# A change to a kernel

A Trainium2 kernel in Tile. Each change is traced through the code before it is run; then its result is given, and at the end why.

## The inputs

From the reference program:

~~~python
D_MODEL = 1024
BATCH = 1
SEQ = 1024
DEPTH = 1
HEAD_DIM = 64
D_A = D_MODEL // 4
D_B = 3 * D_MODEL // 8
D_C = 3 * D_MODEL // 8
D_MIX = D_A + D_B + D_C
N_HEADS_A = D_A // HEAD_DIM
N_BLOCKS_B = D_B // HEAD_DIM
N_HEADS_C = D_C // HEAD_DIM
CHUNK = 128
CONV_B = 4
LRU_C = 8.0
LORA_W = 64
LORA_A = 64
LORA_G = 128
D_FF = 2816
CONV_FF = 3
N_MOD = 6
EPS = 1e-6
LN_EPS = 1e-5
GN_EPS = 64e-5
P_A = 2 * D_A
P_B = 2 * D_B
P_C = 3 * D_C + LORA_W + LORA_A + LORA_G
P_IN = P_A + P_B + P_C
_first_inputs = first_inputs
_narrow_inputs = first_inputs
CHUNK_2 = 64
D_MIX_2 = D_MODEL
S5_WIDTH = D_MIX_2 // 2
S5_GROUP = 16
S5_GROUPS = S5_WIDTH // S5_GROUP
S5_STATE = 64
S5_DT_MIN = 0.001
S5_DT_MAX = 0.1
RET_WIDTH = D_MIX_2 - S5_WIDTH
RET_HEADS = 4
RET_DV = RET_WIDTH // RET_HEADS
RET_DK = RET_DV // 2
D_IN = S5_WIDTH + 2 * RET_HEADS * RET_DK + 2 * RET_WIDTH
CONV_W = 3
ROPE_BASE = 10000.0
DEEPNORM_ALPHA = (2.0 * DEPTH) ** 0.25
DEEPNORM_BETA = (8.0 * DEPTH) ** -0.25
def setup_inputs(seed=0):
    out = dict(first_inputs(seed))
    for name, value in second_inputs(seed + 1).items():
        if name != "x":
            out[name + "_2"] = value
    return out
def setup_inputs(seed=0):
    import zlib
    import numpy as np
    out = dict(_drawn_inputs(seed))
    spreads = {}
    factors = {'rwkv_k_k': 2.694, 's5_lambda_re_2': 3.237, 's5_glu_b_2': 8.0, 's5_out_gain_2': 4.303}
    for name, (base, spread) in spreads.items():
        noise = np.random.default_rng([zlib.crc32(name.encode()), seed]).standard_normal(out[name].shape)
        drawn = base * np.exp(spread * noise) if base else spread * noise
        out[name] = __import__('jax').numpy.asarray(drawn.astype(out[name].dtype))
    for name, factor in factors.items():
        out[name] = (out[name] * factor).astype(out[name].dtype)
    return out
~~~

## The kernel

This version passes the check below. Parts that the changes do not touch are left out, as marked.

~~~python
import math
from contextlib import ExitStack
import numpy as np
import concourse.bass as bass
from concourse import mybir
F32 = mybir.dt.float32
F32R = mybir.dt.float32r
AF = mybir.ActivationFunctionType
ALU = mybir.AluOpType
PSUM = bass.MemoryType.PSUM
DRAM = bass.MemoryType.DRAM
P = 128
D = 1024
S = 1024
T = 512
KT = 8
FF = 22
GROUPS = [4, 4, 4, 4, 4, 2]
EPS = 1e-6
LN_EPS = 1e-5
GN_EPS = 64e-5
DECAY = -math.exp(-0.5)
ALPHA = 2.0 ** 0.25
_PAR = [
# ... lines 25 to 29 left out
    ("s5_d_2", 4), ("s5_glu_b_2", 4), ("s5_out_gain_2", 4), ("ret_gn_gain_2", 4),
    ("ln1_g_2", 8), ("ln1_b_2", 8), ("ffn_conv_w_2", 66), ("ffn_conv_b_2", 22),
    ("ln2_g_2", 8), ("ln2_b_2", 8),
]
PAR = {}
# ... lines 35 to 38 left out
NPAR = _o
def _constants():
# ... lines 41 to 44 left out
    def put(name, a):
        off[name] = (sum(c.shape[1] for c in cols), a.shape[1])
        cols.append(np.ascontiguousarray(a.astype(f)))
    put("ident", np.eye(P))
    head = (i[:, None] // 64) == (i[None, :] // 64)
    put("ones", np.ones((P, P)))
    put("hones", head * 1.0)
    put("center", np.eye(P) - head / 64.0)
# ... lines 53 to 66 left out
    put("causal", (i[:, None] <= i[None, :]) * 1.0)
    sm = np.ones((P, 64))
    sm[:, 0] = 0.0
    put("scanm", sm)
# ... lines 71 to 73 left out
def _retention():
    f = np.float64
    g = np.log1p(-(2.0 ** (-5.0 - np.arange(4, dtype=f))))
    s, t = np.arange(P)[:, None, None], np.arange(P)[None, None, :]
    keep = (s // 64) <= (t // 64)
    mask = np.where(keep, np.exp(np.abs(t - s) * g[None, :, None]), 0.0) / 8
    gh = np.repeat(g, 32)
    xi = np.exp((np.arange(P)[None, :] + 1.0) * gh[:, None])
    zeta = np.exp((127.0 - np.arange(P))[:, None] * gh[None, :]) / 8
    return np.concatenate([mask.reshape(P, 512), xi, zeta, np.exp(128.0 * gh)[:, None]], 1).astype(np.float32)
def _rope():
    f = np.float32
    fr = np.power(f(10000.0), -np.arange(32, dtype=f) / f(32)).astype(f)
    a = (np.arange(S, dtype=f)[None, :] * np.tile(fr, 4)[:, None]).astype(f)
    return np.stack([np.cos(a), np.sin(a)]).astype(f)
RETC = _retention()
ROPE = _rope()
CONST, COFF = _constants()
def _fm(v):
    return np.ascontiguousarray(np.asarray(v).reshape(-1, P).T)
def _wtiles(w, order):
    k = w.shape[0] // P
    t = w.reshape(k, P, w.shape[1] // P, P).transpose(2, 1, 0, 3)
    return np.ascontiguousarray(t[order]).reshape(len(order), P, k * P)
def _down(w):
    out = []
    a = 0
    for gs in GROUPS:
        fw = 1024 // gs
        blk = w[a * P:(a + gs) * P].reshape(gs, P, D // fw, fw).transpose(2, 1, 0, 3)
        out.append(blk.reshape(D // fw, P, 1024))
        a += gs
    return np.ascontiguousarray(np.concatenate(out, 0))
WIN_C = [19, 20, 13, 14, 15, 10, 16, 11, 17, 12, 18]
WIN_U = [0, 1]
WIN_B = [4, 5, 6, 7, 8, 9]
def layout(inp):
    g = {k: np.asarray(v) for k, v in inp.items()}
    A = {}
# ... lines 113 to 121 left out
    A["w_mod"] = np.ascontiguousarray(g["w_mod"][0])
    w = g["w_in"][0]
    A["w_in"] = _wtiles(w, WIN_C + WIN_U + WIN_B)
    A["w_inv"] = np.ascontiguousarray(
        w[:, 256:512].reshape(2, 4, P, 256).transpose(0, 2, 1, 3)).reshape(2, P, 1024)
# ... lines 127 to 166 left out
class K:
    def __init__(self, tc, A, ctx, dbg=None):
        self.tc, self.nc, self.A, self.ctx = tc, tc.nc, A, ctx
        self.dbgs = dbg or {}
        pool = lambda name, bufs=1, **k: ctx.enter_context(tc.tile_pool(name=name, bufs=bufs, **k))
        self.cst = pool("cst")
        self.xp = pool("xp", 10)
        self.ap = pool("ap", 32)
        self.wp = pool("wp", 3)
        self.gp = pool("gp", 5)
        self.mp = pool("mp", 8)
        self.dp = pool("dp", space=DRAM)
# ... lines 179 to 181 left out
        self.par_t = self.cst.tile([P, NPAR], F32, name="par")
        self.con_t = self.cst.tile([P, CONST.shape[1]], F32, name="con")
# ... lines 184 to 186 left out
    def par(self, name, j=0, n=1):
        o, k = PAR[name]
        return self.par_t[:, o + j:o + j + n]
    def con(self, name):
        o, k = COFF[name]
        return self.con_t[:, o:o + k]
    def small(self, n, name):
        return self.cst.tile([P, n], F32, name=name, tag=name)
    def m2(self, name="m2", w=512, dt=F32):
        return self.mp.tile([P, 520], dt, name=name, tag="m2")[:, 0:w]
    def m4(self, name="m4"):
        return self.mp.tile([P, 1024], F32, name=name, tag="m4", bufs=6)
    def mt(self, w, name, bufs=2):
        return self.mp.tile([P, w], F32, name=name, tag=name, bufs=bufs)
    def x4(self, n, w=512):
        return self.mp.tile([P, 520], F32, name=f"x4{n}", tag=f"x4{n}", bufs=1)[:, 0:w]
    def ps(self, name="px"):
        return self.px.tile([P, 512], F32, name=name, tag="px")
    def pmm(self, name="pm"):
        return self.pm.tile([P, 512], F32, name=name, tag="pm")
    def dram(self, shape, name):
        return self.dp.tile(shape, F32, name=name, tag=name)
    def dbg(self, name, ap):
        if name in self.dbgs:
            self.nc.sync.dma_start(self.dbgs[name], ap)
    def unit(self, src):
        nc = self.nc
        raw = self.wp.tile([P, 1024], F32, name="wr", tag="wr", bufs=2)
        nc.sync.dma_start(raw, src)
        h = self.wp.tile([P, 1024], F32R, name="wh", tag="wh")
        l = self.wp.tile([P, 1024], F32R, name="wl", tag="wl")
        nc.scalar.copy(h, raw)
        nc.vector.tensor_sub(l, raw, h.bitcast(F32))
        return h, l
    def split(self, src):
        nc = self.nc
        h = self.ap.tile([P, T], F32R, name="ah", tag="a")
        l = self.ap.tile([P, T], F32R, name="al", tag="a")
        nc.scalar.copy(h, src)
        nc.vector.tensor_sub(l, src, h.bitcast(F32))
        return h, l
    def mm3(self, ps, w, x, start, stop):
        mm = self.nc.tensor.matmul
        mm(ps, w[1], x[0], start=start, stop=False)
        mm(ps, w[0], x[1], start=False, stop=False)
        mm(ps, w[0], x[0], start=False, stop=stop)
    def gemm(self, u, xs, ps=None):
        ps = self.pmm() if ps is None else ps
        n = len(xs)
        for k, x in enumerate(xs):
            sl = slice(k * P, k * P + P)
            self.mm3(ps, (u[0][:, sl], u[1][:, sl]), x, k == 0, k == n - 1)
        return ps
    def rstd(self, sq, eps, n=1024.0):
        nc = self.nc
        ps = self.ps("st")
        for b in range(4):
            nc.tensor.matmul(ps[:, b:b + 1], sq[:, b * P:b * P + P], self.con("ones")[:, 0:1], start=True, stop=True)
        r = self.mt(4, "rs")
        nc.vector.tensor_scalar(r, ps[:, 0:4], 1.0 / n, eps, op0=ALU.mult, op1=ALU.add)
        nc.scalar.sqrt(r, r)
        nc.vector.reciprocal(r, r)
        dg = self.gp.tile([P, T], F32, name="dg", tag="cv")
        for b in range(4):
            nc.vector.tensor_scalar(dg[:, b * P:b * P + P], self.con("ident"), r[:, b:b + 1], None, op0=ALU.mult)
        pb = self.ps("rb")
        nc.tensor.matmul(pb, self.con("ones"), dg, start=True, stop=True)
        rb = self.gp.tile([P, T], F32, name="rb", tag="rb", bufs=1)
        nc.scalar.copy(rb, pb)
        return rb
    def sumsq(self, tiles):
        nc = self.nc
        acc = self.gp.tile([P, T], F32, name="sq", tag="sq", bufs=1)
        for k, x in enumerate(tiles):
            if k == 0:
                nc.scalar.square(acc, x)
            else:
                t = self.gp.tile([P, T], F32, name="sqt", tag="cv")
                nc.scalar.square(t, x)
                nc.vector.tensor_add(acc, acc, t)
        return acc
    def norm_mod(self, tiles, G, SH):
        nc = self.nc
        rb = self.rstd(self.sumsq(tiles), EPS)
        out = []
        for k, x in enumerate(tiles):
            t = self.gp.tile([P, T], F32, name="nt", tag="cv")
            nc.vector.scalar_tensor_tensor(t, x, G[:, k:k + 1], rb, op0=ALU.mult, op1=ALU.mult)
            h = self.ap.tile([P, T], F32R, name="ah", tag="a")
            l = self.ap.tile([P, T], F32R, name="al", tag="a")
            nc.scalar.activation(h, t, AF.Identity, bias=SH[:, k:k + 1])
            nc.vector.scalar_tensor_tensor(l, t, SH[:, k:k + 1], h.bitcast(F32), op0=ALU.add, op1=ALU.subtract)
            out.append((h, l))
        return out
    def mod_init(self):
        nc = self.nc
        self.cact = self.small(8, "cact")
        nc.scalar.activation(self.cact, self.par("c", 0, 8), AF.Silu)
        self.mod = self.small(48, "mod")
    def mod_chunk(self, m, eng):
        nc = self.nc
        acc = self.m4("macc")
        for k in range(KT):
            raw = self.wp.tile([P, 1024], F32, name="wm", tag="wr", bufs=2)
            nc.sync.dma_start(raw, self.A["w_mod"][k * P:k * P + P, m * 1024:(m + 1) * 1024])
            c = self.cact[:, k:k + 1]
            if k == 0:
                nc.vector.tensor_scalar(acc, raw, c, None, op0=ALU.mult)
            else:
                nc.vector.scalar_tensor_tensor(acc, raw, c, acc, op0=ALU.mult, op1=ALU.add)
            yield
        ps = self.ps("mod")
        for f in range(8):
            nc.tensor.matmul(ps[:, f:f + 1], acc[:, f * P:f * P + P], self.con("ones")[:, 0:1], start=True, stop=True)
        nc.vector.tensor_add(self.mod[:, m * 8:m * 8 + 8], ps[:, 0:8], self.par("b_mod", m * 8, 8))
        yield
    def gain(self, norm, sc, name):
        g = self.small(8, name)
        self.nc.vector.scalar_tensor_tensor(g, self.mod[:, sc * 8:sc * 8 + 8], 1.0, self.par(norm, 0, 8), op0=ALU.add, op1=ALU.mult)
        return g
    def consts1(self):
        nc, A = self.nc, self.A
        ld = lambda name, w: (lambda t: (nc.sync.dma_start(t, A[name]), t)[1])(self.cst.tile([P, w], F32, name=name, tag=name))
        self.sguw = ld("sgu_w", 512)
        self.sgub = ld("sgu_b", 256)
        self.gates = ld("gates", 768)
        self.lora = ld("lora", 768)
        w4 = self.sguw.rearrange("p (h t) -> p h t", h=4)
        nc.vector.tensor_mul(w4, w4, self.con("causal").unsqueeze(1).to_broadcast((P, 4, P)))
        for q in range(2):
            ps = self.ps("rsw")
            for h in range(2):
                nc.tensor.matmul(ps[64 * h:64 * h + 64, 0:P], self.con("ones")[:, 0:64], w4[:, 2 * q + h, :], start=True, stop=True)
            nc.vector.scalar_tensor_tensor(self.sgub[:, q * P:q * P + P], ps[:, 0:P], self.par("sgu_ln_b", q),
                                           self.sgub[:, q * P:q * P + P], op0=ALU.mult, op1=ALU.add)
        self.mu1 = self.small(11, "mu1")
        nc.vector.tensor_scalar(self.mu1, self.par("rwkv_mu", 0, 11), -1.0, 1.0, op0=ALU.mult, op1=ALU.add)
        self.ka1 = self.small(3, "ka1")
        nc.vector.tensor_scalar(self.ka1, self.par("rwkv_k_a", 0, 3), -1.0, 1.0, op0=ALU.mult, op1=ALU.add)
        lam = self.par("lru_lambda", 0, 3)
        a = self.small(3, "spa")
        nc.scalar.activation(a, lam, AF.Abs)
        nc.scalar.activation(a, a, AF.Exp, scale=-1.0)
        nc.scalar.activation(a, a, AF.Ln, bias=1.0)
        b = self.small(3, "spb")
        nc.vector.tensor_scalar(b, lam, -1.0, 0.0, op0=ALU.mult, op1=ALU.max)
        self.sp8 = self.small(3, "sp8")
        nc.vector.tensor_add(a, a, b)
        nc.vector.tensor_scalar(self.sp8, a, 8.0, None, op0=ALU.mult)
        self.sp8n = self.small(3, "sp8n")
        nc.vector.tensor_scalar(self.sp8n, a, -8.0, None, op0=ALU.mult)
        self.tail_c = self.small(11, "tail_c")
        self.tail_x = self.small(9, "tail_x")
        self.h_lru = self.small(3, "h_lru")
        self.state = [self.small(64, f"st{j}") for j in range(3)]
        for j in range(3):
            nc.vector.memset(self.state[j], 0.0)
        self.ttf = [self.small(512, f"ttf{n}") for n in range(2)]
        for n in range(2):
            nc.gpsimd.memset(self.ttf[n], 0.0)
        self.tails = {}
    def conv(self, ps, taps, bias, tail, half, out):
        nc = self.nc
        n = len(taps)
        nc.scalar.activation(out, ps, AF.Identity, bias=bias, scale=taps[0])
        for d in range(1, n):
            nc.vector.scalar_tensor_tensor(out[:, d:], ps[:, :T - d], taps[d], out[:, d:], op0=ALU.mult, op1=ALU.add)
            if half:
                nc.vector.scalar_tensor_tensor(out[:, 0:d], tail[:, n - 1 - d:n - 1], taps[d], out[:, 0:d], op0=ALU.mult, op1=ALU.add)
        if not half:
            nc.scalar.copy(tail, ps[:, T - n + 1:T])
    def w_in(self, half, hs):
        nc, A = self.nc, self.A
        pd = self.dram([22, P, T], f"p{half}")
        self.pd = getattr(self, "pd", {})
        self.pd[half] = pd
        for i, tl in enumerate(WIN_C):
            ps = self.gemm(self.unit(A["w_in"][i]), hs)
            o = self.gp.tile([P, T], F32, name="pc", tag="cv")
            j = tl - 10
            nc.scalar.activation(o, ps, AF.Copy, scale=self.mu1[:, j:j + 1])
            mu = self.par("rwkv_mu", j)
            nc.vector.scalar_tensor_tensor(o[:, 1:], ps[:, :T - 1], mu, o[:, 1:], op0=ALU.mult, op1=ALU.add)
            if half:
                nc.vector.scalar_tensor_tensor(o[:, 0:1], self.tail_c[:, j:j + 1], mu, o[:, 0:1], op0=ALU.mult, op1=ALU.add)
            else:
                nc.scalar.copy(self.tail_c[:, j:j + 1], ps[:, T - 1:T])
            nc.sync.dma_start(pd[j], o)
            yield
        uv = [self.unit(A["w_inv"][n]) for n in range(2)]
        for b2 in range(2):
            ps = self.pmm()
            for b in range(2):
                sl = slice((2 * b2 + b) * P, (2 * b2 + b + 1) * P)
                for k in range(KT):
                    u, kk = uv[k // 4], k % 4
                    x = (hs[k][0][:, sl], hs[k][1][:, sl])
                    w = (u[0][:, kk * 256:kk * 256 + 256], u[1][:, kk * 256:kk * 256 + 256])
                    o = ps[:, b * 256:b * 256 + 256]
                    nc.tensor.matmul(o, x[1], w[0], start=k == 0, stop=False)
                    nc.tensor.matmul(o, x[0], w[1], start=False, stop=False)
                    nc.tensor.matmul(o, x[0], w[0], start=False, stop=k == KT - 1)
            v = self.gp.tile([P, T], F32, name="pv", tag="cv")
            nc.scalar.activation(v, ps, AF.Gelu_apprx_tanh)
            nc.sync.dma_start(pd[13 + b2], v)
            yield
        for n in range(2):
            ps = self.gemm(self.unit(A["w_in"][11 + n]), hs)
            u = self.gp.tile([P, T], F32, name="pu", tag="cv")
            nc.scalar.activation(u, ps, AF.Gelu_apprx_tanh)
            nc.sync.dma_start(pd[11 + n], u)
            yield
        for n in range(6):
            ps = self.gemm(self.unit(A["w_in"][13 + n]), hs)
            o = self.gp.tile([P, T], F32, name="pb", tag="cv")
            if n < 3:
                taps = [self.par("lru_conv_w", 3 * (3 - d) + n) for d in range(4)]
                self.conv(ps, taps, self.par("lru_conv_b", n), self.tail_x[:, 3 * n:3 * n + 3], half, o)
            else:
                nc.scalar.activation(o, ps, AF.Gelu_apprx_tanh)
            nc.sync.dma_start(pd[15 + n], o)
            yield
    def take(self, half, j, name="pt"):
        t = self.m2(name)
        self.nc.sync.dma_start(t, self.pd[half][j])
        return t
    def sgu(self, half, put):
        nc = self.nc
        w4 = self.sguw.rearrange("p (h t) -> p h t", h=4)
        vs = []
        for b2 in range(2):
            v = self.take(half, 13 + b2, "sv")
            vv = v.rearrange("p (b d) -> p b d", b=2)
            for b in range(2):
                st = self.mt(6, "bst")
                mv = self.mt(2, "bmv")
                nc.vector.bn_stats(st, vv[:, b])
                nc.vector.bn_aggr(mv, st)
                rr = self.mt(1, "brs")
                nc.vector.tensor_scalar(rr, mv[:, 1:2], LN_EPS, None, op0=ALU.add)
                nc.scalar.sqrt(rr, rr)
                nc.vector.reciprocal(rr, rr)
                nc.vector.tensor_scalar(vv[:, b], vv[:, b], mv[:, 0:1], rr, op0=ALU.subtract, op1=ALU.mult)
            vs.append(vv)
            yield
        for q in range(2):
            u = self.take(half, 11 + q, "su")
            ps = self.ps("sg")
            for n in range(4):
                for h in range(2):
                    hd = 2 * q + h
                    nc.tensor.matmul(ps[64 * h:64 * h + 64, n * P:n * P + P], vs[n // 2][:, n % 2, hd * 64:hd * 64 + 64],
                                     w4[:, hd, :], start=True, stop=True)
            t = self.m2("st")
            t3, p3 = (a.rearrange("p (n t) -> p n t", n=4) for a in (t, ps))
            nc.vector.scalar_tensor_tensor(t3, p3, self.par("sgu_ln_g", q),
                                           self.sgub[:, q * P:q * P + P].unsqueeze(1).to_broadcast((P, 4, P)),
                                           op0=ALU.mult, op1=ALU.add)
            nc.vector.tensor_mul(t, t, u)
            put(q, t)
            yield
    def lru(self, half, put):
        nc = self.nc
        for j in range(3):
            xr = self.take(half, 15 + j, "xr")
            g = []
            for n, bn in enumerate(("lru_b_a", "lru_b_x")):
                ps = self.ps("lg")
                nc.tensor.matmul(ps, self.gates[:, (3 * n + j) * P:(3 * n + j + 1) * P], xr, start=True, stop=True)
                t = self.m2("lgt")
                nc.scalar.activation(t, ps, AF.Sigmoid, bias=self.par(bn, j))
                g.append(t)
            r, i = g
            nc.vector.tensor_mul(i, i, xr)
            a = xr
            nc.scalar.activation(a, r, AF.Exp, scale=self.sp8n[:, j:j + 1])
            nc.scalar.activation(r, r, AF.Tanh, scale=self.sp8[:, j:j + 1])
            a2 = self.m2("a2")
            nc.scalar.square(a2, a)
            nc.vector.scalar_tensor_tensor(r, a2, 1.0, r, op0=ALU.add, op1=ALU.mult)
            nc.scalar.sqrt(r, r)
            nc.vector.tensor_mul(i, i, r)
            h = a2
            nc.vector.tensor_tensor_scan(h, a, i, self.h_lru[:, j:j + 1] if half else 0.0, op0=ALU.mult, op1=ALU.add)
            if not half:
                nc.vector.tensor_copy(self.h_lru[:, j:j + 1], h[:, T - 1:T])
            yg = self.take(half, 18 + j, "yg")
            nc.vector.tensor_mul(h, h, yg)
            put(2 + j, h)
            yield
    def rwkv(self, half, put):
        nc = self.nc
        mm = nc.tensor.matmul
        CH = 8
# ... lines 481 to 488 left out
        for j in range(3):
# ... lines 490 to 524 left out
            AR, BK = self.m4("AR"), self.m4("BK")
# ... lines 526 to 530 left out
            E = cm.rearrange("p (c e t) -> p c e t", c=4, e=2)
# ... lines 532 to 550 left out
            BT, UV, RX = self.m4("BT"), self.m4("UV"), self.m4("RX")
# ... lines 552 to 573 left out
            M = []
# ... lines 575 to 598 left out
            def nt(h, c, q):
                s, b = (0, q) if q < 2 else (1, q - 2)
                o = (64 if s == 0 else 0) + 32 * b
                return M[h][32 * q:32 * q + 32, c, s, o:o + 32]
            blocks = [(h, c) for h in range(2) for c in range(4)]
            TT = self.m2("TT")
# ... lines 605 to 613 left out
            X = self.mt(256, "X", 2)
# ... lines 615 to 627 left out
            for lv in range(1, 5):
# ... lines 629 to 634 left out
                X = self.mt(256, "X", 2)
# ... lines 636 to 648 left out
            F = self.ttf[j % 2]
# ... lines 650 to 656 left out
            for u, (h, c) in enumerate(blocks):
                for s in range(2):
                    q = 2 * s
                    o = 32 if s else 96
                    mm(pn[32 * q + 32:32 * q + 64, 0, u], M[h][32 * q:32 * q + 32, c, s, o:o + 32], TTv[32 * q:32 * q + 32, u, 0],
                       start=True, stop=True, tile_position=(32 * q, 32 * q + 32))
            X = self.mt(256, "X", 2)
# ... lines 664 to 675 left out
            W = self.m2("W")
# ... lines 677 to 689 left out
            MR = self.m4("MR")
            MR5 = MR.rearrange("p (c s n k) -> p c s n k", c=4, s=2, n=2)
            for s in range(2):
# ... lines 693 to 695 left out
                for c in range(4):
                    for h in range(2):
                        hs_ = slice(64 * h, 64 * h + 64)
                        mm(p4[hs_, c, 0], W3[rs, 4 * h + c], BT4[rs, c, s, 64 * h:64 * h + 64], start=True, stop=True)
                        mm(p4[hs_, c, 1], W3[rs, 4 * h + c], M[h][rs, c, s, 64 * s:64 * s + 64], start=True, stop=True)
                nc.vector.tensor_sub(MR5[:, :, s, 0], self.con("id64").unsqueeze(1).to_broadcast((P, 4, 64)), p4[:, :, 0])
                nc.vector.tensor_sub(MR5[:, :, s, 1], A4[:, :, 3 * s], p4[:, :, 1])
            yield
            SC = self.m2("SC")
            S3 = SC.rearrange("p (c v) -> p c v", c=CH)
            nc.vector.tensor_scalar(S3[:, 0], self.state[j], ef[:, CH:CH + 1], None, op0=ALU.mult)
            for ch in range(CH):
                c, s = ch // 2, 1 - ch % 2
                ps = self.ps("sc")
                for h in range(2):
# ... lines 711 to 713 left out
                    mm(ps[hs_, 0:64], MR5[hs_, c, s, 0], S3[hs_, ch], start=False, stop=True)
                dst = S3[:, ch + 1] if ch < CH - 1 else self.state[j]
                nc.vector.tensor_scalar(dst, ps[:, 0:64], ef[:, ch:ch + 1], None, op0=ALU.mult)
            yield
# ... lines 718 to 729 left out
            pv = self.ps("gn")
            mm(pv, self.con("hones"), t, start=True, stop=True)
            nc.vector.tensor_scalar(t, pv, 1.0 / 64, GN_EPS, op0=ALU.mult, op1=ALU.add)
            nc.scalar.sqrt(t, t)
# ... lines 734 to 742 left out
    def scan_mask(self):
        if not hasattr(self, "scm"):
            self.scm = self.small(512, "scm")
            self.nc.gpsimd.tensor_copy(self.scm.rearrange("p (c t) -> p c t", c=8),
                                       self.con("scanm").unsqueeze(1).to_broadcast((P, 8, 64)))
        return self.scm
    def mix1(self, half):
        yd = self.dram([8, P, T], f"y{half}")
        self.yd = getattr(self, "yd", {})
        self.yd[half] = yd
        def put(k, t):
            self.nc.sync.dma_start(yd[k], t)
        yield from self.sgu(half, put)
        yield from self.lru(half, put)
        yield from self.rwkv(half, put)
    def acts(self, src):
        out = []
        for k in range(KT):
            t = self.gp.tile([P, T], F32, name="ya", tag="cv")
            self.nc.sync.dma_start(t, src[k])
            out.append(self.split(t))
        return out
    def w_out1(self, half, ys, xs):
        nc = self.nc
        for f in range(8):
            ps = self.gemm(self.unit(self.A["w_out"][f]), ys)
            x = self.xp.tile([P, T], F32, name="x", tag="x")
            nc.sync.dma_start(x, self.A["xT"][f, :, half * T:half * T + T])
            nc.vector.scalar_tensor_tensor(x, ps, self.mod[:, 16 + f:17 + f], x, op0=ALU.mult, op1=ALU.add)
            xs.append(x)
            yield
    def ffn(self, blk, half, hs, acc):
        nc, A = self.nc, self.A
        sfx = "" if blk == 1 else "_2"
        up, down = A[f"up{blk}"], A[f"down{blk}"]
        tails = self.tails.setdefault(blk, self.small(44, f"ft{blk}"))
        first = 0
        un = 0
        pend = None
        def down_group(grp):
            nonlocal un
            n0, gs, gt = grp
            per = 8 // gs
            for uu in range(gs):
                u = self.unit(down[un])
                un += 1
                for q in range(per):
                    f = uu * per + q
                    ps = self.pmm()
                    for k in range(gs):
                        o = k * per * P + q * P
                        self.mm3(ps, (u[0][:, o:o + P], u[1][:, o:o + P]), gt[k], k == 0, k == gs - 1)
                    if blk == 1:
                        nc.vector.scalar_tensor_tensor(acc[f], ps, self.mod[:, 40 + f:41 + f], acc[f], op0=ALU.mult, op1=ALU.add)
                    elif n0 == 0:
                        nc.vector.scalar_tensor_tensor(acc[f], acc[f], ALPHA, ps, op0=ALU.mult, op1=ALU.add)
                    else:
                        nc.vector.tensor_add(acc[f], acc[f], ps)
                yield
        for gs in GROUPS:
            cvs = []
            for i in range(gs):
                n = first + i
                ps = self.gemm(self.unit(up[n]), hs)
                cv = self.gp.tile([P, T], F32, name="cv", tag="cv")
                taps = [self.par("ffn_conv_w" + sfx, 22 * (2 - d) + n) for d in range(3)]
                self.conv(ps, taps, self.par("ffn_conv_b" + sfx, n), tails[:, 2 * n:2 * n + 2], half, cv)
                nc.scalar.activation(cv, cv, AF.Silu)
                cvs.append(cv)
                yield
            gt = []
            for i in range(gs):
                n = first + i
                ps = self.gemm(self.unit(up[22 + n]), hs)
                nc.vector.tensor_mul(cvs[i], cvs[i], ps)
                gt.append(self.split(cvs[i]))
                yield
            if pend is not None:
                yield from down_group(pend)
            pend = (first, gs, gt)
            first += gs
        yield from down_group(pend)
    def s5_prep(self):
        nc, A = self.nc, self.A
        mul, add, sub = nc.vector.tensor_mul, nc.vector.tensor_add, nc.vector.tensor_sub
        NG = 32
        self.Ed, self.Gd, self.Fd = (self.dram([4, P, 1024], n) for n in ("s5E", "s5G", "s5F"))
        self.tab = self.dram([4, 3, P, 520], "s5t")
        sgn = self.con("sign")
        q = {}
        def sm(name):
            q[name] = self.cst.tile([P, NG], F32, name="s5" + name, tag="s5" + name)
            return q[name]
# ... lines 836 to 861 left out
        wr, wi, dn = sm("wr"), sm("wi"), sm("dn")
# ... lines 863 to 878 left out
        PR, PI = (pw[:, 288 * n:288 * n + 288].rearrange("p (g k) -> p g k", k=9) for n in range(2))
        rv = self.m2("s5rv")
        QR, QI = (rv[:, 256 * n:256 * n + 256].rearrange("p (g k) -> p g k", k=8) for n in range(2))
# ... lines 882 to 915 left out
        s5d = self.cst.tile([P, 8], F32, name="s5d", tag="s5d")
# ... lines 917 to 926 left out
        for b in range(4):
            gs = slice(8 * b, 8 * b + 8)
            E = self.m4("s5E")
# ... lines 930 to 946 left out
            for k0 in (1, 0):
                F = self.m4("s5F")
# ... lines 949 to 971 left out
        for _ in range(3):
# ... lines 973 to 977 left out
        for b in range(4):
# ... lines 979 to 1002 left out
            yield
    def consts2(self):
        nc = self.nc
        self.s5x = self.small(32, "s5x")
        nc.gpsimd.memset(self.s5x, 0.0)
        self.retR = self.small(256, "retR")
        nc.gpsimd.memset(self.retR, 0.0)
    def w_in2(self, half, hs):
        nc, A = self.nc, self.A
        pd = self.dram([12, P, T], f"q{half}")
        ud = self.dram([2, P, 1024], f"u{half}")
        self.qd = getattr(self, "qd", {})
        self.ud = getattr(self, "ud", {})
        self.qd[half], self.ud[half] = pd, ud
        def tokens(cols):
            pss = [self.pmm() for _ in range(4)]
            for un in range(4):
                u = self.unit(A["w_in2t"][un])
                for b in range(4):
                    for kk in range(2):
                        k = 2 * un + kk
                        x = [cols(t, b) for t in hs[k]]
                        w = [t[:, kk * 512:kk * 512 + 512] for t in u]
                        nc.tensor.matmul(pss[b], x[1], w[0], start=k == 0, stop=False)
                        nc.tensor.matmul(pss[b], x[0], w[1], start=False, stop=False)
                        nc.tensor.matmul(pss[b], x[0], w[0], start=False, stop=k == KT - 1)
                yield pss
        uts = [self.m4("ut") for _ in range(2)]
        for f in range(4):
            ps = self.gemm(self.unit(A["w_in2"][8 + f]), hs)
            o = self.gp.tile([P, T], F32, name="pu", tag="cv")
            for b in range(2):
                nc.scalar.copy(o[:, b * 256:b * 256 + 256].rearrange("p (l h n) -> p l h n", l=2, h=4),
                               ps[:, b * 256:b * 256 + 256].rearrange("p (n h l) -> p l h n", n=32, h=4))
            pt = self.ps("ut")
            for i in range(4):
                nc.tensor.transpose(pt[:, i * P:i * P + P], o[:, i * P:i * P + P], self.con("ident"))
            for b in range(2):
                nc.scalar.copy(uts[b].rearrange("p (g l c) -> p l g c", g=32, l=2)[:, :, 8 * f:8 * f + 8],
                               pt[:, b * 256:b * 256 + 256].rearrange("p (l g c) -> p l g c", l=2, g=8))
            yield
        for b in range(2):
            u8 = self.m4("u8")
            nc.vector.transpose(u8, uts[b])
            nc.sync.dma_start(ud[b], u8)
        yield
        for n in range(4):
            ps = self.gemm(self.unit(A["w_in2"][n]), hs)
            o = self.gp.tile([P, T], F32, name="pq", tag="cv")
            nc.scalar.copy(o, ps)
            nc.sync.dma_start(pd[n], o)
            yield
        for pss in tokens(lambda t, i: t[:, i * P:i * P + P]):
            yield
        for b in range(4):
            o = self.gp.tile([P, T], F32, name="pv", tag="cv")
            nc.scalar.copy(o, pss[b])
            nc.sync.dma_start(pd[4 + b], o)
        for n in range(4):
            ps = self.gemm(self.unit(A["w_in2"][4 + n]), hs)
            o = self.gp.tile([P, T], F32, name="pg", tag="cv")
            nc.scalar.activation(o, ps, AF.Silu)
            nc.sync.dma_start(pd[8 + n], o)
            yield
    def s5(self, half, put):
        nc = self.nc
        mul, add, sub = nc.vector.tensor_mul, nc.vector.tensor_add, nc.vector.tensor_sub
        ys = []
        for b in range(4):
            E, G, F = self.m4("E"), self.m4("G"), self.m4("F")
# ... lines 1073 to 1134 left out
        for f2 in range(2):
            u = self.unit(self.A["glu"][f2])
            for f in range(2):
# ... lines 1138 to 1142 left out
                z = self.gp.tile([P, T], F32, name="glz", tag="cv")
                nc.scalar.activation(z, ps, AF.Sigmoid, bias=self.par("s5_glu_b_2", n))
                mul(ys[n], ys[n], z)
            yield
        rb = self.rstd(self.sumsq(ys), LN_EPS, 512.0)
        for n in range(4):
            nc.vector.scalar_tensor_tensor(ys[n], ys[n], self.par("s5_out_gain_2", n), rb, op0=ALU.mult, op1=ALU.mult)
            put(n, ys[n])
        yield
    def ret(self, half, put):
        nc = self.nc
        mul, add, sub = nc.vector.tensor_mul, nc.vector.tensor_add, nc.vector.tensor_sub
        mm = nc.tensor.matmul
        pd = self.qd[half]
        ld = lambda src, name: (lambda t: (nc.sync.dma_start(t, src), t)[1])(self.m2(name))
        cos, sin = (ld(self.A["rope"][n, :, half * T:half * T + T], f"rope{n}") for n in range(2))
        rc = self.m4("retc")[:, 0:769]
        nc.sync.dma_start(rc, self.A["ret"])
        mask = rc[:, 0:512].rearrange("p (h t) -> p h t", h=4)
# ... lines 1162 to 1165 left out
        for n in range(2):
            a1, a2 = ld(pd[2 * n], "r1"), ld(pd[2 * n + 1], "r2")
            t = self.m4("rt")
            mul(t[:, 0:512], a2, sin)
            mul(t[:, 512:1024], a1, sin)
# ... lines 1171 to 1176 left out
        q, k = qk
        qx = self.m4("qx")
        for n in range(2):
            mul(v4(qx[:, n * 512:n * 512 + 512]), v4(q[n]), b4(xi))
        kt = self.m4("kt")
        for n in range(2):
            ps = self.ps("rk")
            for b in range(4):
                nc.tensor.transpose(ps[:, b * P:b * P + P], k[n][:, b * P:b * P + P], self.con("ident"))
            mul(v4(kt[:, n * 512:n * 512 + 512]), v4(ps), b4(zeta))
        yield
        vs = []
        for c2 in range(2):
            v = self.m4("rv")
            nc.sync.dma_start(v.rearrange("p (b x) -> p b x", b=2), pd[4 + 2 * c2:6 + 2 * c2].rearrange("b p x -> p b x"))
            v3 = v.rearrange("p (h e) -> p h e", h=8)
# ... lines 1193 to 1196 left out
        RS = self.m4("RS").rearrange("p (b n e) -> p b n e", b=4, n=2)
        carry = self.retR.rearrange("p (n e) -> p n e", n=2)
        nc.gpsimd.tensor_copy(RS[:, 0], carry)
        for b in range(4):
            ps = self.ps("rr")[:, 0:256].rearrange("p (n e) -> p n e", n=2)
            for h in range(4):
                hs = slice(32 * h, 32 * h + 32)
                for n in range(2):
                    mm(ps[hs, n], kt[:, n * 512 + b * P + 32 * h:n * 512 + b * P + 32 * h + 32], vs[b][:, h * P:h * P + P], start=True, stop=True)
            dst = RS[:, b + 1] if b < 3 else carry
            nc.vector.scalar_tensor_tensor(dst, RS[:, b], g128, ps, op0=ALU.mult, op1=ALU.add)
        yield
        for h in range(4):
# ... lines 1210 to 1225 left out
            pv = self.ps("rv")
            mm(pv, self.con("ones"), t, start=True, stop=True)
            nc.vector.tensor_scalar(t, pv, 1.0 / P, LN_EPS, op0=ALU.mult, op1=ALU.add)
            nc.scalar.sqrt(t, t)
# ... lines 1230 to 1234 left out
            yield
    def mix2(self, half):
        yd = self.dram([8, P, T], f"z{half}")
        self.zd = getattr(self, "zd", {})
        self.zd[half] = yd
        def put(k, t):
            self.nc.sync.dma_start(yd[k], t)
        yield from self.s5(half, put)
        yield from self.ret(half, put)
    def norm_final(self, half, xs):
        nc = self.nc
        xd = self.dram([8, P, T], f"xn{half}")
        self.xn = getattr(self, "xn", {})
        self.xn[half] = xd
        rb = self.rstd(self.sumsq(xs), EPS)
        out = []
        for k, x in enumerate(xs):
            t = self.gp.tile([P, T], F32, name="nt", tag="cv")
            nc.vector.scalar_tensor_tensor(t, x, self.par("norm_final", k), rb, op0=ALU.mult, op1=ALU.mult)
            nc.sync.dma_start(xd[k], t)
            out.append(self.split(t))
        return out
    def w_out2(self, half, ys, xs):
        nc = self.nc
        for f in range(8):
            ps = self.gemm(self.unit(self.A["w_out2"][f]), ys)
            x = self.xp.tile([P, T], F32, name="x", tag="x")
            nc.sync.dma_start(x, self.xn[half][f])
            nc.vector.scalar_tensor_tensor(x, x, ALPHA, ps, op0=ALU.mult, op1=ALU.add)
            xs.append(x)
            yield
    def layer_norm(self, xs, g, b):
        nc = self.nc
        acc = self.gp.tile([P, T], F32, name="sm", tag="sq", bufs=1)
        nc.vector.tensor_add(acc, xs[0], xs[1])
        for x in xs[2:]:
            nc.vector.tensor_add(acc, acc, x)
        ps = self.ps("mu")
        nc.tensor.matmul(ps, self.con("ones"), acc, start=True, stop=True)
        for x in xs:
            nc.vector.scalar_tensor_tensor(x, ps, -1.0 / 1024, x, op0=ALU.mult, op1=ALU.add)
        rb = self.rstd(self.sumsq(xs), LN_EPS)
        for k, x in enumerate(xs):
            nc.vector.scalar_tensor_tensor(x, x, self.par(g, k), rb, op0=ALU.mult, op1=ALU.mult)
            nc.scalar.activation(x, x, AF.Identity, bias=self.par(b, k))
def weave(main, fill, ratio):
    acc = 0.0
    for _ in main:
        acc += ratio
        while fill is not None and acc >= 1.0:
            acc -= 1.0
            if next(fill, "end") == "end":
                fill = None
    if fill is not None:
        for _ in fill:
            pass
def run(g):
    for _ in g:
        pass
def body(tc, A, out, dbg=None, upto=99):
    with ExitStack() as ctx:
        k = K(tc, A, ctx, dbg)
        nc = tc.nc
        k.mod_init()
        k.consts1()
        k.consts2()
        xload = lambda half: [(lambda t: (nc.sync.dma_start(t, A["xT"][f, :, half * T:half * T + T]), t)[1])(
            k.xp.tile([P, T], F32, name="x0", tag="x")) for f in range(8)]
        for m in (1, 0):
            run(k.mod_chunk(m, None))
        G1 = k.gain("norm_mix", 1, "G1")
        h = k.norm_mod(xload(0), G1, k.mod[:, 0:8])
        prep = k.s5_prep()
        weave(k.w_in(0, h), prep, 1.0)
        h = k.norm_mod(xload(1), G1, k.mod[:, 0:8])
        weave(k.w_in(1, h), k.mix1(0), 1.5)
        for m in (2, 4, 3, 5):
            run(k.mod_chunk(m, None))
        k.dbg("mod", k.mod)
        xa, xb = [], []
        run(k.w_out1(0, k.acts(k.yd[0]), xa))
        G2 = k.gain("norm_ffn", 4, "G2")
        h = k.norm_mod(xa, G2, k.mod[:, 24:32])
        weave(k.ffn(1, 0, h, xa), k.mix1(1), 0.6)
        run(k.w_out1(1, k.acts(k.yd[1]), xb))
        for n in range(8):
            k.dbg(f"x2_{n}", xa[n])
        h2a = k.norm_final(0, xa)
        h = k.norm_mod(xb, G2, k.mod[:, 24:32])
        run(k.w_in2(0, h2a))
        weave(k.ffn(1, 1, h, xb), k.mix2(0), 0.3)
        ya = []
        run(k.w_out2(0, k.acts(k.zd[0]), ya))
        for n in range(8):
            k.dbg(f"z0_{n}", k.zd[0][n])
        h2b = k.norm_final(1, xb)
        k.layer_norm(ya, "ln1_g_2", "ln1_b_2")
        for n in range(8):
            k.dbg(f"x3_{n}", ya[n])
        run(k.w_in2(1, h2b))
        h = [k.split(x) for x in ya]
        weave(k.ffn(2, 0, h, ya), k.mix2(1), 0.3)
        yb = []
        run(k.w_out2(1, k.acts(k.zd[1]), yb))
        k.layer_norm(ya, "ln2_g_2", "ln2_b_2")
        for n in range(8):
            nc.sync.dma_start(out[n * P:n * P + P, 0:T], ya[n])
        k.layer_norm(yb, "ln1_g_2", "ln1_b_2")
        h = [k.split(x) for x in yb]
        run(k.ffn(2, 1, h, yb))
        k.layer_norm(yb, "ln2_g_2", "ln2_b_2")
        for n in range(8):
            nc.sync.dma_start(out[n * P:n * P + P, T:2 * T], yb[n])
def kernel(**inputs):
    import concourse.bacc as _bacc
    import concourse.tile as _tile
    from concourse import mybir as _mybir
    from concourse.bass_utils import run_bass_kernel_spmd as _run
    nc = _bacc.Bacc("TRN2", target_bir_lowering=False, num_devices=1)
    arrays, A = {}, {}
    for name, a in layout(inputs).items():
        arrays[f"in_{name}_dram"] = a
        A[name] = nc.dram_tensor(f"in_{name}_dram", a.shape, _mybir.dt.from_np(a.dtype), kind="ExternalInput").ap()
    out = nc.dram_tensor("out_0_dram", (D, S), _mybir.dt.float32, kind="ExternalOutput").ap()
    with _tile.TileContext(nc) as tc:
        body(tc, A, out)
    r = _run(nc, [arrays], core_ids=[0])
    return np.ascontiguousarray(r.results[0]["out_0_dram"].T)[None]
~~~

## The check

Each version is built for the chip and then run in the instruction-level simulator with its race detector on. The run must end, and the outputs must be finite and agree with the reference within bounds. A version can fail by a data race, a semaphore race, a deadlock, NaN or inf, wrong values, a read of memory that it has not written, or a refusal by the build. The simulator fills memory that was never written with NaN and refuses most reads of bytes that still belong to an earlier tile. Tile gives a tile its slot at its first write; tiles of one tag take their slots in the order in which the code first writes them, while other ready work may be reordered; a deadlock over slots is found when the kernel is built. The race detector takes semaphore waits and drains, with what follows from them, as order. Queue order serves between TensorE's matmuls and transposes, except in the row-tile case below; on another engine it does not order a compute instruction's write after an earlier compute instruction's read, whatever the distance. It also counts as data races, when nothing orders them, two engines on one PSUM bank and 32-partition quadrant, reads included; two matmuls from different row tiles of one tiling mode into one bank and quadrant; and two Pool instructions in which different Q7 cores both read or both write the same 16 partitions, the cores being counted from each operand's start partition. A wait on an engine's compute instruction covers its earlier compute instructions. Most reads of SBUF or PSUM bytes last written under another tensor's name are refused, padding included.

## Change 1, to the kernel above

~~~diff
--- before.py
+++ after.py
@@ -1,5 +1,6 @@
 import math
 from contextlib import ExitStack
+from itertools import chain
 import numpy as np
 import concourse.bass as bass
 from concourse import mybir
@@ -265,9 +266,9 @@
                 nc.scalar.square(t, x)
                 nc.vector.tensor_add(acc, acc, t)
         return acc
-    def norm_mod(self, tiles, G, SH):
-        nc = self.nc
-        rb = self.rstd(self.sumsq(tiles), EPS)
+    def norm_mod(self, tiles, G, SH, rb=None):
+        nc = self.nc
+        rb = self.rstd(self.sumsq(tiles), EPS) if rb is None else rb
         out = []
         for k, x in enumerate(tiles):
             t = self.gp.tile([P, T], F32, name="nt", tag="cv")
@@ -285,19 +286,22 @@
         self.mod = self.small(48, "mod")
     def mod_chunk(self, m, eng):
         nc = self.nc
-        acc = self.m4("macc")
+        acc = [self.gp.tile([P, T], F32, name="macc", tag="cv") for _ in range(2)]
         for k in range(KT):
             raw = self.wp.tile([P, 1024], F32, name="wm", tag="wr", bufs=2)
             nc.sync.dma_start(raw, self.A["w_mod"][k * P:k * P + P, m * 1024:(m + 1) * 1024])
             c = self.cact[:, k:k + 1]
-            if k == 0:
-                nc.vector.tensor_scalar(acc, raw, c, None, op0=ALU.mult)
-            else:
-                nc.vector.scalar_tensor_tensor(acc, raw, c, acc, op0=ALU.mult, op1=ALU.add)
-            yield
-        ps = self.ps("mod")
+            for n in range(2):
+                r = raw[:, n * T:n * T + T]
+                if k == 0:
+                    nc.vector.tensor_scalar(acc[n], r, c, None, op0=ALU.mult)
+                else:
+                    nc.vector.scalar_tensor_tensor(acc[n], r, c, acc[n], op0=ALU.mult, op1=ALU.add)
+            yield
+        ps = self.pmm("mod")
         for f in range(8):
-            nc.tensor.matmul(ps[:, f:f + 1], acc[:, f * P:f * P + P], self.con("ones")[:, 0:1], start=True, stop=True)
+            o = (f % 4) * P
+            nc.tensor.matmul(ps[:, f:f + 1], acc[f // 4][:, o:o + P], self.con("ones")[:, 0:1], start=True, stop=True)
         nc.vector.tensor_add(self.mod[:, m * 8:m * 8 + 8], ps[:, 0:8], self.par("b_mod", m * 8, 8))
         yield
     def gain(self, norm, sc, name):
@@ -752,9 +756,9 @@
         self.yd[half] = yd
         def put(k, t):
             self.nc.sync.dma_start(yd[k], t)
+        yield from self.rwkv(half, put)
         yield from self.sgu(half, put)
         yield from self.lru(half, put)
-        yield from self.rwkv(half, put)
     def acts(self, src):
         out = []
         for k in range(KT):
@@ -1258,7 +1262,11 @@
         nc = self.nc
         for f in range(8):
             ps = self.gemm(self.unit(self.A["w_out2"][f]), ys)
-            x = self.xp.tile([P, T], F32, name="x", tag="x")
+            if half:
+                two = self.m4("x2") if f % 2 == 0 else two
+                x = two[:, (f % 2) * T:(f % 2) * T + T]
+            else:
+                x = self.xp.tile([P, T], F32, name="x", tag="x")
             nc.sync.dma_start(x, self.xn[half][f])
             nc.vector.scalar_tensor_tensor(x, x, ALPHA, ps, op0=ALU.mult, op1=ALU.add)
             xs.append(x)
@@ -1277,17 +1285,17 @@
         for k, x in enumerate(xs):
             nc.vector.scalar_tensor_tensor(x, x, self.par(g, k), rb, op0=ALU.mult, op1=ALU.mult)
             nc.scalar.activation(x, x, AF.Identity, bias=self.par(b, k))
-def weave(main, fill, ratio):
+def weave(main, fill, ratio, steps=None):
     acc = 0.0
-    for _ in main:
+    n = 0
+    while steps is None or n < steps:
+        if next(main, "end") == "end":
+            return
+        n += 1
         acc += ratio
-        while fill is not None and acc >= 1.0:
+        while acc >= 1.0:
             acc -= 1.0
-            if next(fill, "end") == "end":
-                fill = None
-    if fill is not None:
-        for _ in fill:
-            pass
+            next(fill, "end")
 def run(g):
     for _ in g:
         pass
@@ -1295,34 +1303,43 @@
     with ExitStack() as ctx:
         k = K(tc, A, ctx, dbg)
         nc = tc.nc
-        k.mod_init()
-        k.consts1()
-        k.consts2()
         xload = lambda half: [(lambda t: (nc.sync.dma_start(t, A["xT"][f, :, half * T:half * T + T]), t)[1])(
             k.xp.tile([P, T], F32, name="x0", tag="x")) for f in range(8)]
+        x0 = xload(0)
+        k.mod_init()
+        rb = k.rstd(k.sumsq(x0), EPS)
         for m in (1, 0):
             run(k.mod_chunk(m, None))
         G1 = k.gain("norm_mix", 1, "G1")
-        h = k.norm_mod(xload(0), G1, k.mod[:, 0:8])
-        prep = k.s5_prep()
-        weave(k.w_in(0, h), prep, 1.0)
-        h = k.norm_mod(xload(1), G1, k.mod[:, 0:8])
-        weave(k.w_in(1, h), k.mix1(0), 1.5)
-        for m in (2, 4, 3, 5):
-            run(k.mod_chunk(m, None))
+        h0 = k.norm_mod(x0, G1, k.mod[:, 0:8], rb)
+        k.consts1()
+        k.consts2()
+        wa = k.w_in(0, h0)
+        mods = chain(*(k.mod_chunk(m, None) for m in (2, 4, 3, 5)))
+        weave(wa, mods, 1.0, 11)
+        h1 = k.norm_mod(xload(1), G1, k.mod[:, 0:8])
+        fill = k.mix1(0)
+        main = chain(wa, k.w_in(1, h1))
+        for _ in range(32):
+            weave(main, fill, R1, 1)
+            next(mods, None)
+        run(fill)
+        run(mods)
         k.dbg("mod", k.mod)
         xa, xb = [], []
         run(k.w_out1(0, k.acts(k.yd[0]), xa))
         G2 = k.gain("norm_ffn", 4, "G2")
         h = k.norm_mod(xa, G2, k.mod[:, 24:32])
-        weave(k.ffn(1, 0, h, xa), k.mix1(1), 0.6)
-        run(k.w_out1(1, k.acts(k.yd[1]), xb))
+        fill = chain(k.mix1(1), k.s5_prep())
+        weave(k.ffn(1, 0, h, xa), fill, 0.9)
+        weave(k.w_out1(1, k.acts(k.yd[1]), xb), fill, 0.9)
         for n in range(8):
             k.dbg(f"x2_{n}", xa[n])
         h2a = k.norm_final(0, xa)
         h = k.norm_mod(xb, G2, k.mod[:, 24:32])
         run(k.w_in2(0, h2a))
-        weave(k.ffn(1, 1, h, xb), k.mix2(0), 0.3)
+        run(fill)
+        weave(k.ffn(1, 1, h, xb), k.mix2(0), 0.32)
         ya = []
         run(k.w_out2(0, k.acts(k.zd[0]), ya))
         for n in range(8):
@@ -1333,18 +1350,23 @@
             k.dbg(f"x3_{n}", ya[n])
         run(k.w_in2(1, h2b))
         h = [k.split(x) for x in ya]
-        weave(k.ffn(2, 0, h, ya), k.mix2(1), 0.3)
+        main = k.ffn(2, 0, h, ya)
+        weave(main, k.mix2(1), 0.36, 66 - 6)
         yb = []
         run(k.w_out2(1, k.acts(k.zd[1]), yb))
+        k.layer_norm(yb, "ln1_g_2", "ln1_b_2")
+        run(main)
+        h = [k.split(x) for x in yb]
+        main = k.ffn(2, 1, h, yb)
+        weave(main, iter(()), 0, 8)
         k.layer_norm(ya, "ln2_g_2", "ln2_b_2")
         for n in range(8):
             nc.sync.dma_start(out[n * P:n * P + P, 0:T], ya[n])
-        k.layer_norm(yb, "ln1_g_2", "ln1_b_2")
-        h = [k.split(x) for x in yb]
-        run(k.ffn(2, 1, h, yb))
+        run(main)
         k.layer_norm(yb, "ln2_g_2", "ln2_b_2")
         for n in range(8):
             nc.sync.dma_start(out[n * P:n * P + P, T:2 * T], yb[n])
+R1 = 1.6
 def kernel(**inputs):
     import concourse.bacc as _bacc
     import concourse.tile as _tile
~~~

### Trace

1. The hunks in order.
 - The `chain` import.
 - `norm_mod` takes an optional `rb`.
 - `mod_chunk` accumulates in two `[P, T]` tiles of tag `cv` (pool `gp`, 5 slots) instead of one `m4`, and its result goes to `pmm`.
 - `mix1` runs `rwkv` first.
 - `w_out2` with `half` set takes four `m4` tiles (6 slots), two x blocks in each.
 - `weave` gains `steps` and no longer drains `fill`.
 - `body`: x0 is loaded and its `rb` computed first; `mods` and `mix1(0)` are interleaved with `w_in`; `s5_prep` is chained behind `mix1(1)`; `mix2` gets ratios 0.32 and 0.36; the tail is reordered.
 - `R1 = 1.6` at module level.

2. `rb` is tag `rb`, `bufs=1`. It is written by `k.rstd(k.sumsq(x0), EPS)` and last read in `norm_mod(x0, G1, k.mod[:, 0:8], rb)`. Between them are two `mod_chunk` runs and `gain`; neither calls `rstd`, so no second `rb` is needed inside that span. `consts1` moves after this point. The users of `mu1`, `tail_c` and `tails` are generators started later, because `wa = k.w_in(0, h0)` executes nothing until its first `next`. Closed.

3. `mod_chunk` arithmetic. For k=0 `acc[n] = raw[:, n*512:...]*c` with n = 0, 1, then seven accumulations. For f=0, o=0 in `acc[0]`; for f=5, o=128 in `acc[1]`, old column 640; for f=7, o=384, old column 896. The columns agree. `ps` is a 512-wide fp32 bank; each of the eight matmuls is complete on its own with start and stop, so a `first_mm` clearing the bank's bits harms no open group (the Trainium skill's PSUM page says bits are cleared, not data). VectorE reads one PSUM input there, `ps[:, 0:8]`; legal.

4. Can the long-lived `macc` tiles starve `cv`? One chunk has 9 yields. `weave(wa, mods, 1.0, 11)` advances mods 11 times: chunk 2 entirely, two steps of chunk 4. Then `norm_mod(xload(1), ...)` runs with 2 of 5 `cv` slots held. Its `sqt`, `dg` and `nt` are each consumed before the next is needed, so 3 slots suffice. A `w_in` step uses one `cv`. Each macc's own `wr` loads are released by VectorE reads. No cycle: program order itself always has a free slot.

5. mods count: 4×9 = 36 yields; 11 + up to 32 = 43, then `run(mods)`. `mod[:, 16:24]` (chunk 2), chunks 4, 3 and 5 are complete before `w_out1(0)`, `G2` and `ffn`. Closed.

6. `mix1(0)` against `w_in`. `w_in` has 11+2+2+6 = 21 yields. After 11, `pd[0][0..10]` are written, the C blocks that `rwkv` takes. `main` then has 10+21 = 31 yields. Each `weave(main, fill, R1, 1)` restarts `acc`: 0+1.6 gives one fill step, and the 0.6 is lost. So fill step n follows main step n. Main step 1 writes 13, step 2 writes 14, steps 3–4 write 11–12, steps 5–10 write 15–20. Could `sgu` read `pd[0][13]` too early? `rwkv` shows at least two yields per j, three j's, so `sgu` begins no earlier than call 7, and `lru` four later, call 11, after step 10. Call 32 finds `main` ended. `run(fill)` then drains. `w_in(1)` writes the separate `p1`. Every DRAM row is written first.

7. Tag `a` (32 slots): h0 16 + h1 16 = 32 live while `wa` finishes; `w_in` takes none. Exactly full, not over. x0 is released after its `norm_mod`, so `xload(1)` obtains x slots. `m4` under `rwkv` includes AR, BK, BT, UV, RX, MR; `macc` no longer competes there.

8. `weave` does not drain: is `mix1(1)` whole before `acts(k.yd[1])`? `ffn` yields 44 up steps and 22 down steps = 66; 66×0.9 = 59.4, so 59 fill steps. `sgu` has 4, `lru` 3, leaving 52 for `rwkv`, 17 per j; part of `rwkv` is left out, so its yields cannot be counted, but the printed ones are few. `w_out1(1)` then gives 7 more. `run(fill)` completes `s5_prep` before `mix2(0)`, so the s5 tables are written before being read.

9. Does `s5_prep` in `w_out1(1)` close a cycle over x slots? `xa` (8) and `xb` (8) exceed 10, so xb waits for `norm_final(0, xa)`. That needs `a` (16 ys + 16 = 32), `cv`, and `px` tiles whose order now follows those of `s5_prep`; `s5_prep` needs nothing of xb. No cycle in the printed lines. If `s5_prep` is still suspended at `w_in2(0)`, it may hold `m4` tiles such as a table while `w_in2` needs two `ut` and a `u8`. Three of six would suffice for `w_in2`; what is held lies in left-out lines.

10. `mix2` is not drained either. 66×0.32 = 21.12 gives 21 steps; 60×0.36 = 21.6 gives 21. The last `put` stands before the last `yield`, so N calls suffice for N yields. Printed yields: glu 2, gain 1, ret 2+4, that is 9; the four-block `s5` loop is left out and may add up to 12, three per block. A shortfall would leave `zd` rows unwritten, read by `acts`. Both ratios landing on 21 are at least consistent with a common need; nothing printed shows a shortfall.

11. Pause at 60 of `ffn(2, 0)`: yields 8, 20, 32, 44, 56, then 4 up steps = 60. All up gemms are traced, hs is dead. Live `a`: groups 5 and 6, 8+4 = 12; `acts(zd[1])` 16; total 28 ≤ 32. `cvs` are already split. `tails[2]` is fully written for half 1. Six steps of down remain; `run(main)` finishes them on `ya` before `h = [k.split(x) for x in yb]`.

12. `x2`: four `m4` of 6, kept to the end. f=0 takes a new `two`, f=1 its second half 512:1024; each half gets its DMA from `self.xn[half][f]` before the VectorE read, with `norm_final(1, xb)` having written `xn1`. After `mix2(1)` nobody takes `m4`. `yb` is normalised before ffn(2,1). The first 8 steps of ffn(2,1) touch no acc: `down_group` starts only in group 2. `a`: 16+8 = 24. `layer_norm(ya)` then uses `sq`, `rb` and `cv`, all free. `iter(())` is never advanced, since `acc` stays 0.

13. Weighing: the riskiest new access is `acts(k.zd[1])` after an undrained `mix2(1)`; the put-before-yield order with 21 steps closes it as far as the printed lines reach. Next is `w_in2(0)` taking `m4` with `s5_prep` suspended. No certain fault was met. The forecast is a pass, with the residue on unwritten DRAM or a slot deadlock.

Verdict before the run: it passes the check (chance of passing: 77 in 100).

### Result

The version passed the check.

## Why change 1 passed

A near version deadlocked:

~~~text
DeadlockException: Deadlock detected!
Tile ah_18576 (needed by I-18578, InstTensorCopy from kernel.py::226) is waiting for a slot of tag 'a' of pool 'ap' (bufs=32); all of that tag's slots are held by ah_15875, ah_15879, ah_15883, ah_15887, ah_15891, ah_15895, ah_15899, ah_15903, ah_18230, ah_18266, ah_18338, ah_18374, ah_18552, ah_18558, ah_18564, ah_18570, al_15876, al_15880, al_15884, al_15888, al_15892, al_15896, al_15900, al_15904, al_18231, al_18267, al_18339, al_18375, al_18553, al_18559, al_18565, al_18571.
[cut]
~~~

From that version to this one:

~~~diff
--- before.py
+++ after.py
@@ -1352,5 +1352,5 @@
         h = [k.split(x) for x in ya]
         main = k.ffn(2, 0, h, ya)
-        weave(main, k.mix2(1), 0.36, 66 - 10)
+        weave(main, k.mix2(1), 0.36, 66 - 6)
         yb = []
         run(k.w_out2(1, k.acts(k.zd[1]), yb))
~~~

The break point is tag `a`, 32 slots, when `main = k.ffn(2, 0, h, ya)` is suspended. Its yields run 8, 20, 32, 44, 56; group 6 adds four gemm steps (60), then 4 + 2 down steps (66).

Stopped at `66 - 10` = 56, group 6's gemms are untraced, so `h` (16 tiles) stays live beside group 5's `gt` (8). `k.acts(k.zd[1])` needs 16 more and only 8 fit. The message shows this: eight `ah`/`al` pairs numbered 15875 to 15904 (likely `h`), four from 18230 to 18375 (likely `gt`), four from 18552 to 18571 (likely `acts`), 32 in all, with `ah_18576` waiting, likely the fifth pair. The gemms that would release `h` come only in `run(main)`. Their `unit` and `pmm` tiles follow those of `w_out2`, which needs all of `acts`; hence the likely cycle.

With `66 - 6` = 60, every gemm reading `h` is already traced. What stays live is 8 + 4 of `gt`, plus 16: 28 of 32.

The deciding rule, from the check's text and the message, is that a tag's tiles take slots at first write in code order.

On a chip. No chip run of this version is shown, and a pass in the simulator leaves that open.

The trace in hindsight. The forecast was right. Step 11 decided it: yields "8, 20, 32, 44, 56", pause at 60, "total 28 ≤ 32", which is exactly the count the near version's run shows matters. Steps 8, 9 and 10 rested partly on left-out lines: the `rwkv` yields, the `m4` tiles held by `s5_prep`, and the yields of the `s5` block loop with `ret`'s final `put`. The pass settles these for this program: 59 fill steps sufficed before the reads of `k.acts(k.yd[1])`, which are traced ahead of the 7 fill steps that `w_out1(1)` adds, 21 calls of `mix2` left no unwritten `zd` row to be read, and `w_in2(0)` found its `m4` slots. Step 13 ranked the `zd` reads above the slot count of step 11.

To carry over. When a generator is suspended so that other work can be traced before its end, list which operand tiles its untraced steps still read, and add them to the tiles the inserted work takes from the same tag.
